# A change to a kernel

A Trainium2 kernel in Tile. Each change is traced through the code before it is run; then its result is given, and at the end why.

## The inputs

From the reference program:

~~~python
D_MODEL = 2048
BATCH = 1
SEQ = 256
DEPTH = 2
DEC_BATCH = 8
DEC_SEQ = 1
PAST_LEN = 1024
PAGE_SIZE = 128
MIX_WIDTH = D_MODEL
N_MEM = 256
MEM_HEADS = 4
MEM_HD = 128
MEM_Q_DIM = MEM_HEADS * MEM_HD
WINDOW = 128
SWA_HD = 64
SWA_Q_HEADS = (MIX_WIDTH - MEM_Q_DIM) // SWA_HD
SWA_KV_HEADS = 4
SWA_GROUP = SWA_Q_HEADS // SWA_KV_HEADS
SWA_Q_DIM = SWA_Q_HEADS * SWA_HD
SWA_KV_DIM = SWA_KV_HEADS * SWA_HD
N_BUCKETS = 32
MAX_DISTANCE = WINDOW
HG_DK = 128
HG_DV = 128
HG_HEADS = (MIX_WIDTH - MEM_Q_DIM) // HG_DV
HG_K_DIM = HG_HEADS * HG_DK
HG_V_DIM = HG_HEADS * HG_DV
HG_CHUNK = 64
N_SWA_LAYERS = (DEPTH + 1) // 2
N_HG_LAYERS = DEPTH // 2
SWA_SPLITS = (SWA_Q_DIM, SWA_KV_DIM, SWA_KV_DIM, MEM_Q_DIM, MIX_WIDTH)
HG_SPLITS = (HG_K_DIM, HG_K_DIM, HG_V_DIM, MEM_Q_DIM, MIX_WIDTH)
DEEPNORM_ALPHA = (2.0 * DEPTH) ** 0.25
DEEPNORM_BETA = (8.0 * DEPTH) ** -0.25
LN_EPS = 1e-5
RMS_EPS = 1e-6
kernel_name = 'swa_sink_hgrn2_memxattn_hybrid_step'
def setup_inputs(seed: int = 0) -> dict:
    key = jax.random.key(seed)
    ks = jax.random.split(key, 20)
    def nrm(k, shape, scale=1.0):
        return jax.random.normal(k, shape, jnp.float32) * scale
    win_buf = min(WINDOW, PAST_LEN)
    d_in = D_MODEL ** -0.5
    return {
        'x_prompt': nrm(ks[0], (BATCH, SEQ, D_MODEL)),
        'x_sample': nrm(ks[1], (DEC_BATCH, DEC_SEQ, D_MODEL)),
        'cache_mem_k': nrm(ks[2], (DEPTH, DEC_BATCH, N_MEM, MEM_HEADS, MEM_HD)),
        'cache_mem_v': nrm(ks[3], (DEPTH, DEC_BATCH, N_MEM, MEM_HEADS, MEM_HD)),
        'cache_swa_k': nrm(ks[4], (N_SWA_LAYERS, DEC_BATCH, win_buf, SWA_KV_HEADS, SWA_HD)),
        'cache_swa_v': nrm(ks[5], (N_SWA_LAYERS, DEC_BATCH, win_buf, SWA_KV_HEADS, SWA_HD)),
        'state_hgrn': nrm(ks[6], (N_HG_LAYERS, DEC_BATCH, HG_HEADS, HG_DK, HG_DV), 0.5),
        'mem_prompt': nrm(ks[7], (BATCH, N_MEM, D_MODEL)),
        'rel_bias': nrm(ks[8], (N_BUCKETS, SWA_Q_HEADS), 0.5),
        'swa_w_in': nrm(ks[9], (N_SWA_LAYERS, D_MODEL, sum(SWA_SPLITS)), d_in),
        'swa_sinks': nrm(ks[10], (N_SWA_LAYERS, SWA_Q_HEADS), 0.5),
        'hg_w_in': nrm(ks[11], (N_HG_LAYERS, D_MODEL, sum(HG_SPLITS)), d_in),
        'hg_lb_logits': nrm(ks[12], (DEPTH, HG_K_DIM)),
        'hg_norm_w': 1.0 + nrm(ks[13], (N_HG_LAYERS, HG_V_DIM), 0.02),
        'w_mem_k': nrm(ks[14], (DEPTH, D_MODEL, MEM_Q_DIM), d_in),
        'w_mem_v': nrm(ks[15], (DEPTH, D_MODEL, MEM_Q_DIM), d_in),
        'w_out': nrm(ks[16], (DEPTH, MIX_WIDTH, D_MODEL), DEEPNORM_BETA * MIX_WIDTH ** -0.5),
        'ln_w': 1.0 + nrm(ks[17], (DEPTH, D_MODEL), 0.02),
        'ln_b': nrm(ks[18], (DEPTH, D_MODEL), 0.02),
    }
def setup_inputs(seed=0):
    import zlib
    import numpy as np
    out = dict(_drawn_inputs(seed))
    spreads = {}
    factors = {'cache_mem_k': 4.951,
     'cache_mem_v': 3.771,
     'rel_bias': 3.549,
     'swa_sinks': 8.0,
     'hg_norm_w': 8.0}
    for name, (base, spread) in spreads.items():
        noise = np.random.default_rng([zlib.crc32(name.encode()), seed]).standard_normal(out[name].shape)
        drawn = base * np.exp(spread * noise) if base else spread * noise
        out[name] = jnp.asarray(drawn.astype(out[name].dtype))
    for name, factor in factors.items():
        out[name] = (out[name] * factor).astype(out[name].dtype)
    return out
~~~

## The kernel

This version passes the check below. Parts that the changes do not touch are left out, as marked.

~~~python
import math
from collections import deque
from contextlib import ExitStack, nullcontext
import numpy as np
import concourse.bass as bass
import concourse.tile as tile
from concourse import mybir
from concourse._compat import with_exitstack
F32 = mybir.dt.float32
F16 = mybir.dt.float16
I32 = mybir.dt.int32
AF = mybir.ActivationFunctionType
ALU = mybir.AluOpType
AX = mybir.AxisListType
P = 128
NC = 16
TP = 256
TS = 8
T = TP + TS
NQ = 12
WARM = 7
TA = 176
TB = T - TA
NSPLIT = 8
GR = 4
LROW = P * 287 + 32
NM = 4
HD = 12
NG1 = 8
LATER = tuple(range(6, HD))
SW = 1024.0
SA = 8.0
SP = 1024.0
SK = 2048.0
CP = 1.0 / (SW * SA)
CSWA = 0.125 / (SA * SA)
CMEM = (128.0 ** -0.5) / (SA * SA)
MASKED = -1.0e30
ALPHA = 4.0 ** 0.25
LN_EPS = 1e-5
RMS_EPS = 1e-6
HALVES = ((0, slice(0, 64), slice(64, P)), (1, slice(64, P), slice(0, 64)))
LEVELS = (1, 2, 4, 8, 16, 32, 64)
KEPT = P // 2 + 2 * TS
NMASK = (len(LEVELS) - 1) * 64
SM_LB = 0
SM_NORM = SM_LB + 2 * HD
SM_LNW = SM_NORM + HD
SM_LNB = SM_LNW + 2 * NC
SM_SINK = SM_LNB + 2 * NC
SM_N = SM_SINK + 26
class Stream:
    def __init__(self, nc, pool, nraw, nsplit):
        self.nc, self.pool = nc, pool
        self.nraw, self.nsplit = nraw, nsplit
        self.units = []
        self.raw = {}
        self.hl = {}
    def add(self, src, fn, scale=SW, pre=None, split=True, whole=False, home=None):
        self.units.append((src, fn, scale, pre, split, split and not whole, home))
    def parts(self, i):
        n = 4 if i == 0 else 2 if i < 4 else 1
        src = self.units[i][0]
        if isinstance(src, list):
            return [None]
        w = src.shape[1] // n
        return [slice(k * w, (k + 1) * w) for k in range(n)]
    def load(self, i):
        t = self.pool.tile([P, 2048], F32, tag="raw", name=f"raw{i}", bufs=self.nraw)
        for k, s in enumerate(self.parts(i)):
            if s is None:
                for home, src in self.units[i][0]:
                    self.nc.sync.dma_start(home(t), src)
                continue
            self.nc.sync.dma_start(t[:, s], self.units[i][0][:, s])
            if i < 4:
                self.after_load(i, k)
        self.raw[i] = t
    def prep(self, i):
        _, _, scale, _, split, _, home = self.units[i]
        raw = self.raw[i]
        if not split:
            self.hl[i] = raw
            return
        if home:
            hl = home(i)
        else:
            hl = self.pool.tile([P, 2, 2048], F16, tag="hl", name=f"hl{i}", bufs=self.nsplit)
        for k, s in enumerate(self.parts(i)):
            if i < 4:
                self.before_split(i, k)
# ... lines 92 to 98 left out
    def run(self, pump):
        n = len(self.units)
        loaded = prepped = 0
        free = 0
        def loads():
            nonlocal loaded
            while loaded < n and loaded < free + self.nraw:
                self.load(loaded)
                loaded += 1
        loads()
        for i in range(n):
            while prepped < min(loaded, i + self.nsplit):
                self.prep(prepped)
                if self.units[prepped][5] and free == prepped:
                    free += 1
                prepped += 1
                loads()
            self.units[i][1](self.hl.pop(i))
            del self.raw[i]
            while free < prepped and (free <= i or self.units[free][5]):
                free += 1
            loads()
            pump(i)
            if prepped < n and self.units[prepped][3] is not None:
                self.units[prepped][3](self.raw[prepped])
@with_exitstack
def trunk_kernel(
# ... lines 126 to 130 left out
    w_in0: bass.AP,
    w_in1: bass.AP,
    w_mk: bass.AP,
    w_mv: bass.AP,
    w_o: bass.AP,
    c_mk: bass.AP,
    c_mv: bass.AP,
    c_sk: bass.AP,
    c_sv: bass.AP,
    state: bass.AP,
    small: bass.AP,
    relb: bass.AP,
# ... lines 143 to 156 left out
):
    nc = tc.nc
    mm = nc.tensor.matmul
    cp = ctx.enter_context(tc.tile_pool(name="cp", bufs=1))
    ps = ctx.enter_context(tc.tile_pool(name="ps", bufs=1, space=bass.MemoryType.PSUM))
    dp = ctx.enter_context(tc.tile_pool(name="dp", bufs=1, space=bass.MemoryType.DRAM))
    def bank(tag, bufs, name):
        return ps.tile([P, 512], F32, tag=tag, name=name, bufs=bufs)
    stream = Stream(nc, cp, 4, 4)
    xres = cp.tile([P, NC, T], F32, name="xres")
    small_t = cp.tile([P, SM_N], F32, name="small_t")
    nc.gpsimd.dma_start(small_t, small)
    ident = cp.tile([P, P], F32, name="ident")
    nc.gpsimd.dma_start(ident, ident_d)
    ident16 = cp.tile([P, P], F16, name="ident16")
    l0 = ExitStack()
    pm = l0.enter_context(tc.tile_pool(name="pm", bufs=1))
    rel_t = pm.tile([33, 24], F32, name="rel_t")
    nc.gpsimd.memset(rel_t[32:33], MASKED)
    nc.gpsimd.dma_start(rel_t[0:32], relb)
    oneh_t = cp.tile([33, 383 + P], F32, tag="ms", name="oneh_t", bufs=2)
    nc.scalar.dma_start(oneh_t, onehot_d)
    sinks_t = small_t[: TS * NQ, SM_SINK + 24 :]
    ones_ln = cp.tile([P, P], F32, name="ones_ln")
    nc.vector.memset(ones_ln, 1.0 / 2048.0)
    nones = cp.tile([P, P], F32, name="nones")
    nc.gpsimd.memset(nones, -1.0 / P)
    ones_rms = cp.tile([P, P], F32, name="ones_rms")
    nc.vector.memset(ones_rms, 1.0 / 128.0)
    eps_rms = cp.tile([P, 1], F32, name="eps_rms")
    nc.vector.memset(eps_rms, RMS_EPS)
    nsink = pm.tile([P, 24], F32, name="nsink")
    nsinks = pm.tile([TS * NQ, 2], F32, name="nsinks")
    lb = cp.tile([P, HD], F32, name="lb")
    hl_lb = cp.tile([P, 4, HD], F32, name="hl_lb")
    lbw = cp.tile([P, 4, HD], F32, name="lbw")
    l_t = cp.tile([24, 383], F32, tag="ms", name="l_t", bufs=2)
    l_d = dp.tile([24, LROW], F32, name="l_d")[:, :]
    bias_s = pm.tile([P, 2, NQ], F32, name="bias_s")
    kept = {pi: dp.tile([P, 2, KEPT], F32, name=f"kept{pi}") for pi in sorted({h // 2 for h in LATER})}
    def small_work():
        with ExitStack() as behind:
            for first in (*stream.settled, first_mm[0]):
                behind.enter_context(tc.issue_after(first.ins))
            small_ops()
    def small_ops():
        nc.vector.tensor_copy(ident16, ident)
        nc.vector.tensor_scalar_mul(nsink, small_t[:, SM_SINK : SM_SINK + 24], -1.0)
        nc.vector.tensor_scalar_mul(nsinks, sinks_t, -1.0)
        lg = small_t[:, SM_LB : SM_LB + 2 * HD].rearrange("p (l h) -> p l h", l=2)
        nc.vector.tensor_tensor(lbw[:, 0], lg[:, 0], lg[:, 1], op=ALU.max)
        for l in range(2):
# ... lines 209 to 226 left out
    def split_all(items, scale):
        for hi, _, src in items:
            nc.scalar.activation(hi, src, AF.Copy, scale=scale)
        for hi, lo, src in items:
            nc.vector.scalar_tensor_tensor(lo, src, scale, hi, op0=ALU.mult, op1=ALU.subtract)
    def split_from(dst_hi, dst_lo, src, scale):
        split_all([(dst_hi, dst_lo, src)], scale)
    xhl = cp.tile([P, 2, NC, T], F16, name="xhl")
    mhl = pm.tile([P, 2, NC, TP], F16, name="mhl")
    mix = cp.tile([P, NC, T], F32, name="mix")
    bhl = mix.bitcast(F16).rearrange("p c (s t) -> p s c t", s=2)
    mqhl = cp.tile([P, 2, NM, T], F16, name="mqhl")
    mkhl = cp.tile([P, 2, NM, TP], F16, name="mkhl")
    mvhl = cp.tile([P, 2, 2, 512], F16, name="mvhl")
    def x_part(i, k):
        return slice(k, k + 1) if i == 0 else slice(4 * i + 2 * k, 4 * i + 2 * k + 2)
    def load_x(i, k):
        c = x_part(i, k)
        nc.sync.dma_start(xres[:, c], xT[:, c])
    def split_x(i, k):
        c = x_part(i, k)
        split_from(xhl[:, 0, c], xhl[:, 1, c], xres[:, c], SA)
    stream.after_load, stream.before_split = load_x, split_x
    warm = cp.tile([P, 512], F16, tag="ms", name="warm", bufs=2)
    nc.vector.memset(warm, 0.0)
    for i in range(WARM):
        heat = mm(bank("pv", 1, f"warm{i}"), warm[:, :P], warm, start=True, stop=True)
    side = deque()
    def pump(n):
        for _ in range(n):
            while side:
                try:
                    next(side[0])
                    break
                except StopIteration:
                    side.popleft()
            if not side:
                return
    def drain():
        while side:
            for _ in side.popleft():
                pass
    first_mm = []
    def passes(out, lhs, rhs, start, stop):
        mm(out, lhs(0), rhs(0), start=start, stop=False)
        mm(out, lhs(0), rhs(1), start=False, stop=False)
        return mm(out, lhs(1), rhs(0), start=False, stop=stop)
    def proj(hl, src, n, name, cols=slice(None), tag="pj"):
        w = hl.rearrange("p s (c f) -> p s c f", c=NC)
        pt = bank(tag, 2, name)
        for c in range(NC):
            passes(pt[:, :n], lambda s: w[:, s, c], lambda s: src[:, s, c, cols], c == 0, c == NC - 1)
        return pt[:, :n]
    p0 = l0.enter_context(tc.tile_pool(name="p0", bufs=1))
    qst = p0.tile([P, NQ, 2, TP], F16, name="qst")
    qss = p0.tile([P, 2, NQ, TS], F16, name="qss")
    kf = p0.tile([P, 2, T], F32, name="kf")
    kst = p0.tile([P, 2, 2, 2, TP], F16, name="kst")
    vf = p0.tile([P, 2, T], F32, name="vf")
    vhl = p0.tile([P, 2, 2, 256], F16, name="vhl")
    vsn = p0.tile([TS, 256], F32, name="vsn")
    tbias = {}
    def spread_bias(g):
        dst = bass.AP(tensor=l_d.tensor, offset=l_d.offset + g * 32 * 287, ap=[[LROW, 24], [288, 32], [1, 287]])
        src = l_t[:, 96 - 32 * g : 383 - 32 * g].unsqueeze(1).to_broadcast([24, 32, 287])
        nc.gpsimd.dma_start(dst, src)
    def load_bias(j):
        if j < NQ and j not in tbias:
            t = p0.tile([P, 2, 256], F32, tag="tb", name=f"tb{j}", bufs=2)
            src = bass.AP(tensor=l_d.tensor, offset=l_d.offset + 2 * j * LROW + 31, ap=[[287, P], [LROW, 2], [1, 256]])
            nc.sync.dma_start(t, src)
            tbias[j] = t
# ... lines 299 to 321 left out
    def k_done(p, pt):
        nc.scalar.activation(kf[:, p], pt, AF.Copy, scale=CP)
        split_all([(kst[own, 0, p, a], kst[own, 1, p, a], pt[own, :TP]) for a, own, _ in HALVES], 1.0 / SW)
        for a, own, other in HALVES:
            nc.vector.tensor_copy(kst[other, :, p, a], kst[own, :, p, a])
        if p == 1:
            nc.gpsimd.dma_start(kp_o, kf[:, :, P:TP])
    def v_done(p, pt):
        nc.scalar.activation(vf[:, p], pt, AF.Copy, scale=CP)
        if p == 1:
            nc.gpsimd.dma_start(vp_o, vf[:, :, P:TP])
    def v_rows(p):
        f = slice(p * P, (p + 1) * P)
        pt = bank("pt", 2, f"vt{p}")
        for n in range(2):
            nc.tensor.transpose(pt[:, n * P : (n + 1) * P], vf[:, p, n * P : (n + 1) * P], ident)
        nc.tensor.transpose(pt[:TS, 256:384], vf[:, p, TP:T], ident)
        src = pt[:, :256].rearrange("p (n f) -> p n f", n=2)
        split_from(vhl[:, 0, :, f], vhl[:, 1, :, f], src, SA)
        nc.vector.tensor_copy(vsn[:, f], pt[:TS, 256:384])
    def q_unit(j):
        def fn(hl):
            load_bias(j)
            load_bias(j + 1)
            pt = proj(hl, xhl, T, f"q{j}")
            halves = [(qst[own, j, a], qst[other, j, a], pt[own, :TP]) for a, own, other in HALVES]
            split_all(halves + [(qss[:, 0, j], qss[:, 1, j], pt[:, TP:T])], 1.0 / SW)
            side.append(swa_side(j))
        return fn
    def swa_side(j):
        pr = j // 6
        tb = tbias.pop(j)
        s = p0.tile([P, 2, 384], F32, tag="s", name=f"s{j}", bufs=2)
        nm = p0.tile([P, 2, 2], F32, tag="nm", name=f"nm{j}", bufs=2)
        z = p0.tile([P, 2, 2], F32, tag="z", name=f"z{j}", bufs=2)
        es = p0.tile([P, 2, 2], F32, tag="es", name=f"es{j}", bufs=2)
# ... lines 358 to 393 left out
        for a in range(2):
            phl[a] = p0.tile([P, 2, 384], F16, tag="phl", name=f"phl{j}_{a}", bufs=2)
# ... lines 396 to 412 left out
        o = p0.tile([P, 2, 2, 64], F32, tag="ob", name=f"ob{j}", bufs=1)
        nc.vector.tensor_tensor(o, pov, z.rearrange("p a n -> p n a").unsqueeze(3).to_broadcast([P, 2, 2, 64]), op=ALU.mult)
        def turn():
            for n in range(2):
                nc.tensor.transpose(po[:, TP + n * P : TP + (n + 1) * P], o[:, n].rearrange("p a d -> p (a d)"), ident)
            nc.scalar.activation(mix[:, j, :TP], po[:, TP:], AF.Copy, scale=1.0 / (SA * SP))
            done[0].add(j)
# ... lines 420 to 424 left out
    def finish():
        while turns:
            turns.pop()()
    pss = {}
    def sk_pre(raw):
        v = raw.rearrange("p (r b k) -> p r b k", r=2, b=TS)
        nc.vector.tensor_copy(v[:, :, :, 0], kf[:, :, TP:T])
        nc.gpsimd.dma_start(ks_o, raw)
    def sk_unit(hl):
# ... lines 434 to 447 left out
        st = p0.tile([P, 2, TS, NQ], F32, name="st_s")
# ... lines 449 to 455 left out
        R = TS * NQ
# ... lines 457 to 459 left out
        rows = p0.tile([R, 2, P], F32, tag="s", name="rows_sb", bufs=2)
        nm = p0.tile([R, 2], F32, name="nm_s")
        z = p0.tile([R, 2], F32, name="z_s")
        es = p0.tile([R, 2], F32, name="es_s")
# ... lines 464 to 477 left out
        phl = p0.tile([P, 2, 2, R], F16, name="phl_s")
# ... lines 479 to 481 left out
    def sv_pre(raw):
        v = raw.rearrange("p (b f) -> p b f", b=TS)
        for b in range(TS):
            nc.gpsimd.dma_start(v[0:1, b], vsn[b : b + 1])
        nc.gpsimd.dma_start(vs_o, raw)
    def sv_unit(hl):
# ... lines 488 to 505 left out
        done[0].add("swa")
    def mq_unit(h):
        def fn(hl):
            pt = proj(hl, xhl, T, f"mq{h}")
            split_from(mqhl[:, 0, h], mqhl[:, 1, h], pt, 1.0 / SW)
        return fn
    def mk_unit(l, h):
        def fn(hl):
            pt = proj(hl, mhl, TP, f"mk{l}{h}")
            f = cp.tile([P, TP], F32, tag="ms", name=f"mkf{l}{h}", bufs=2)
            nc.scalar.activation(f, pt, AF.Copy, scale=CP)
            nc.gpsimd.dma_start(mk_o[l, :, h], f)
            split_from(mkhl[:, 0, h], mkhl[:, 1, h], pt, 1.0 / SW)
        return fn
    mvp = {}
    def mv_unit(l, t):
        def fn(hl):
# ... lines 523 to 533 left out
            if t == 3:
                for m in range(2):
                    f = cp.tile([P, 512], F32, tag="ms", name=f"mvf{l}{m}", bufs=2)
# ... lines 537 to 540 left out
    def memp_side(l, h):
        sc = bank("sc", 2, f"msc{l}{h}")
        s = cp.tile([P, 2, TP], F32, tag="ms", name=f"ms{l}{h}", bufs=2)
        nm = cp.tile([P, 2], F32, tag="mnm", name=f"mnm{l}{h}", bufs=2)
        z = cp.tile([P, 2], F32, tag="mz", name=f"mz{l}{h}", bufs=2)
        scv = sc.rearrange("p (n m) -> p n m", n=2)
        for n in range(2):
            passes(scv[:, n], lambda i: mqhl[:, i, h, n * P : (n + 1) * P], lambda i: mkhl[:, i, h], True, True)
        nc.vector.tensor_reduce(nm, scv, axis=AX.X, op=ALU.max, negate=True)
        nc.vector.tensor_scalar_mul(nm, nm, CMEM)
        for n in range(2):
            nc.scalar.activation(s[:, n], scv[:, n], AF.Exp, bias=nm[:, n : n + 1], scale=CMEM, accum_out=z[:, n : n + 1])
        nc.vector.reciprocal(z, z)
        for n in range(2):
            nc.vector.tensor_scalar_mul(s[:, n], s[:, n], z[:, n : n + 1])
        yield
        pt = bank("pt", 2, f"mpt{l}{h}")
        for m in range(2):
            for n in range(2):
                nc.tensor.transpose(pt[:, m * 256 + n * P : m * 256 + (n + 1) * P], s[:, n, m * P : (m + 1) * P], ident)
        phl = cp.tile([P, 2, 512], F16, tag="mphl", name=f"mphl{l}{h}", bufs=2)
        split_from(phl[:, 0], phl[:, 1], pt, SP)
        po = bank("pv", 1, f"mpo{l}{h}")
        for m in range(2):
            passes(
                po[:, :TP],
                lambda i: mvhl[:, i, m, h * P : (h + 1) * P],
                lambda i: phl[:, i, m * 256 : (m + 1) * 256],
                m == 0,
                m == 1,
            )
        nc.scalar.activation(mix[:, NQ + h, :TP], po[:, :TP], AF.Copy, scale=1.0 / (SA * SP))
        done[l].add(NQ + h)
        yield
    mst = {}
    def ck_unit(l, t):
        def fn(hl):
            v = hl.rearrange("p s (b h m) -> p s b h m", b=2, h=NM)
# ... lines 579 to 592 left out
    def mems_soft(l):
        R = TS * NM
        sv = mst["s"][:, :128].rearrange("p (r s) -> p r s", s=2)
        st = cp.tile([P, 2 * R], F32, tag="mst", name=f"mst{l}")
# ... lines 597 to 600 left out
        rows = cp.tile([R, TP], F32, tag="mrows", name=f"mrows{l}")
        nm = cp.tile([R, 1], F32, tag="mrnm", name=f"mrnm{l}")
        z = cp.tile([R, 1], F32, tag="mrz", name=f"mrz{l}")
# ... lines 604 to 611 left out
        phl = cp.tile([P, 2 * R, 2], F16, tag="msphl", name=f"msphl{l}")
        split_from(phl[:, :, 0], phl[:, :, 1], pb[:, : 2 * R], SP)
        mst["p"] = phl
    def cv_unit(l, t):
        def fn(hl):
            v = hl.rearrange("p s (b m f) -> p s b m f", b=2, m=2)
            R = TS * NM
# ... lines 619 to 630 left out
            if t == 3:
                so = cp.tile([P, NM, TS], F32, tag="mso", name=f"msos{l}")
# ... lines 633 to 636 left out
    def gate_unit(l, j):
        def fn(hl):
            pt = proj(hl, xhl, T, f"g{l}{j}")
            a = cp.tile([P, T], F32, tag="sil", name=f"sil{l}{j}", bufs=3)
            silu2(a, pt)
            fin[l].append((a, j))
            if len(fin[l]) >= 3:
                gate_fin(l)
        return fn
    fin = {0: deque(), 1: deque()}
    done = {0: set(), 1: set()}
    def gate_fin(l):
        a, j = fin[l].popleft()
        while j not in done[l]:
            pump(1)
        assert (("swa" if l == 0 else j) if j < NQ else "mem") in done[l]
        gate_by(a, mix[:, j], j)
    def gate_by(a, b, j):
        nc.vector.scalar_tensor_tensor(a, a, 0.5 * CP * SA, b, op0=ALU.mult, op1=ALU.mult)
        nc.scalar.activation(bhl[:, 0, j], a, AF.Copy)
        nc.vector.tensor_tensor(bhl[:, 1, j], a, bhl[:, 0, j], op=ALU.subtract)
    def silu2(out, pt):
        nc.scalar.activation(out, pt, AF.Tanh, scale=0.5 * CP)
        nc.vector.scalar_tensor_tensor(out, out, 1.0, pt, op0=ALU.add, op1=ALU.mult)
    acc, steps = {}, {}
    room = xhl.bitcast(F32).rearrange("p s c t -> p (s c t)")
    def out_part(l, i, hl, cols, tag="pj", first=False):
        n = len(range(*cols.indices(T)))
        pt = proj(hl, bhl, n, f"o{l}{i}_{cols.start}", cols, tag)
        with tc.high_priority(400) if first else nullcontext():
            residual(l, i, cols, n, pt)
    def residual(l, i, cols, n, pt):
# ... lines 669 to 679 left out
        else:
            sq = cp.tile([P, T], F32, tag="sq", name=f"sq{l}{i}_{cols.start}", bufs=2)
# ... lines 682 to 688 left out
    def out_unit(l, i):
        def fn(hl):
            if i == 0:
                drain()
                while fin[l]:
                    gate_fin(l)
                for s in range(2):
                    acc[s] = cp.tile([P, T], F32, tag="mphl", name=f"acc{l}{s}", bufs=2)
            if l == 0 or i < NC - NSPLIT:
                out_part(l, i, hl, slice(0, T))
            else:
                held[i] = hl
                out_part(l, i, hl, slice(0, TA))
            if i == NC - 1:
                if l == 0:
                    side.append(layer_norm())
                else:
                    finish_tokens()
        return fn
    held = {}
    H2 = {}
    def hold(i):
        if "p" not in H2:
            l1.close()
            H2["p"] = l2.enter_context(tc.tile_pool(name="p2", bufs=1))
        return H2["p"].tile([P, 2, 2048], F16, tag="held", name=f"held{i}", bufs=NSPLIT)
# ... lines 715 to 736 left out
    def ln_scalars(l, i):
        k = l * NC + i
        return (small_t[:, o + k : o + k + 1] for o in (SM_LNW, SM_LNB))
    def layer_norm():
        def homes(k):
            tags = ("mean", "sil", 3), ("rstd", "sil", 3), ("r0", "sq", 2)
            return [cp.tile([P, T], F32, tag=tag, name=f"{n}{k}", bufs=bufs) for n, tag, bufs in tags]
# ... lines 744 to 756 left out
        def homes(n, at):
            return lambda k: [room[:, at + j * n : at + (j + 1) * n] for j in range(3)]
        def spread(t, n):
            return t.unsqueeze(1).to_broadcast([P, GR, n])
        def group(g):
            return slice(g * GR, (g + 1) * GR)
        first, rest = slice(0, TA), slice(TA, T)
        mean, rstd = norm_factors(1, first, homes(TA, NC * TB))
        def first_group(g, summed, squared):
            z = xres[:, group(g), first]
            nc.vector.tensor_tensor(z, z, spread(mean, TA), op=ALU.subtract)
            with tc.issue_after(summed.ins):
                nc.vector.tensor_tensor(z, z, spread(rstd, TA), op=ALU.mult)
            with tc.issue_after(squared.ins):
                for i in range(g * GR, (g + 1) * GR):
                    w, b = ln_scalars(1, i)
                    nc.scalar.activation(xres[:, i, first], xres[:, i, first], AF.Identity, bias=b, scale=w)
            nc.sync.dma_start(ya_o[:, group(g)], z)
# ... lines 775 to 782 left out
        def centre(mean, var):
            for g in centred:
                tc.keep_in_program_order(mm(centred[g], ident, xres[:, group(g), rest], start=True, stop=False))
            for g in centred:
                mm(centred[g], nones, spread(mean, TB), start=False, stop=True)
            with tc.issue_after(var.ins):
                for g in range(half):
                    z = xres[:, group(g), rest]
                    nc.vector.tensor_tensor(z, z, spread(mean, TB), op=ALU.subtract)
# ... lines 792 to 803 left out
    def mem_unit(q):
        def fn(raw):
            v = raw.rearrange("p (c m) -> p c m", c=8)
            split_from(mhl[:, 0, 8 * q : 8 * q + 8], mhl[:, 1, 8 * q : 8 * q + 8], v, SA)
        return fn
    NB0 = {"q": 0, "mq": 12, "g": 16}
    NB1 = {"q": 0, "f": 12, "v": 24, "mq": 36, "g": 40}
    def wb(w, i):
        return w[i].rearrange("p c f -> p (c f)")
    for g in range(4):
        stream.add(w_kv[:, g], kv_unit(g))
    for j in range(NQ):
        stream.add(wb(w_in0, NB0["q"] + j), q_unit(j))
        if j in (6, 9):
            q = (j - 6) // 3
            stream.add(memT[:, 8 * q : 8 * q + 8].rearrange("p c m -> p (c m)"), mem_unit(q), split=False)
    for h in range(NM):
        stream.add(wb(w_in0, NB0["mq"] + h), mq_unit(h))
        if h == 0:
            stream.add(c_sk, sk_unit, SA, sk_pre)
    for h in range(NM):
        stream.add(wb(w_mk[0], h), mk_unit(0, h))
        if h == 1:
            stream.add(c_sv, sv_unit, SA, sv_pre)
    for t in range(4):
        stream.add(wb(w_mv[0], t), mv_unit(0, t))
    def with_side(fn, gens):
        def f(hl):
            fn(hl)
            side.extend(g() for g in gens)
        return f
    n_mem0 = len(stream.units)
    stream.units[n_mem0 - 1] = (
        stream.units[n_mem0 - 1][0],
        with_side(stream.units[n_mem0 - 1][1], [lambda h=h: memp_side(0, h) for h in range(NM)]),
        *stream.units[n_mem0 - 1][2:],
    )
    gates = {0: [lambda j=j: stream.add(wb(w_in0, NB0["g"] + j), gate_unit(0, j)) for j in range(NC)]}
    gates[0][0]()
    gates[0][1]()
    for t in range(4):
        stream.add(c_mk[0, t], ck_unit(0, t), SA)
        gates[0][2 + t]()
    gates[0][6]()
    for t in range(4):
        stream.add(c_mv[0, t], cv_unit(0, t), SA)
        gates[0][7 + t]()
    for j in range(11, NC):
        gates[0][j]()
    for i in range(NC):
        stream.add(wb(w_o[0], i), out_unit(0, i))
    for h in range(NM):
        stream.add(wb(w_mk[1], h), mk_unit(1, h))
    for t in range(4):
        stream.add(wb(w_mv[1], t), mv_unit(1, t))
    l1 = ExitStack()
    l2 = ExitStack()
    H = {}
    def open_l1():
        l0.close()
        p1 = l1.enter_context(tc.tile_pool(name="p1", bufs=1))
        H["p"] = p1
        H["mask"] = p1.tile([P, NMASK], I32, name="mask_t")
        nc.gpsimd.dma_start(H["mask"], mask_d)
        H["sel"] = p1.tile([P, TS, P], F16, name="sel_t")
        nc.gpsimd.dma_start(H["sel"], sel_d)
        H["qk"] = [p1.tile([P, 2, 2, 2, TP], F16, name=f"qk16_{i}") for i in range(4)]
        H["ones"] = p1.tile([P, P], F16, name="ones16")
        nc.gpsimd.memset(H["ones"], 0.125)
        H["vs"] = [p1.tile([P, P], F16, name=f"vs{i}") for i in range(2)]
        for t in [*(t[:, :, 1] for t in H["qk"]), *H["vs"]]:
            nc.gpsimd.memset(t, 0.0)
    def f_unit(h):
        def fn(hl):
            if h == 0:
                drain()
                open_l1()
            p1 = H["p"]
            pt = proj(hl, xhl, T, f"f{h}")
            i = h % 2
            if i == 0:
                cur["fg"] = p1.tile([P, 2, T], F32, tag="fg", name=f"fg{h}", bufs=2)
                cur["qk"] = p1.tile([P, 2, 2, TP], F32, tag="qk32", name=f"qk32_{h}", bufs=2)
                cur["kk"] = p1.tile([P, 2, TS], F32, tag="kk", name=f"kk{h}", bufs=2)
                cur["ks8"] = p1.tile([P, 2, TS], F32, tag="ks8", name=f"ks8{h}", bufs=2)
            fg, kk, ks8 = cur["fg"][:, i], cur["kk"][:, i], cur["ks8"][:, i]
            th = p1.tile([P, T], F32, tag="th", name=f"th{h}", bufs=2)
            nc.scalar.activation(th, pt, AF.Tanh, scale=0.5 * CP)
            half, mid, half_k, nhalf_k = (hl_lb[:, k, h : h + 1] for k in range(4))
            nc.scalar.activation(fg, th, AF.Identity, bias=mid, scale=half)
            nc.scalar.activation(cur["qk"][:, 1, i], th[:, :TP], AF.Identity, bias=half_k, scale=nhalf_k)
            nc.scalar.activation(kk, th[:, TP:T], AF.Identity, bias=half_k, scale=nhalf_k)
            nc.vector.tensor_scalar_mul(ks8, kk, 1.0 / (SA * SK))
        return fn
    cur = {}
    def hq_unit(h):
        def fn(hl):
            p1 = H["p"]
            pt = proj(hl, xhl, T, f"hq{h}")
            if h % 2 == 0:
                cur["q"] = p1.tile([P, 2, T], F32, tag="hq", name=f"hqs{h}", bufs=2)
            silu2(cur["q"][:, h % 2], pt)
            if h % 2 == 1:
                side.append(hg_side(h // 2, cur["q"], cur["vn"], cur["fg"], cur["qk"]))
        return fn
    later, due = [], []
    def hv_unit(h):
        def fn(hl):
            p1 = H["p"]
            i = h % 2
            pt = proj(hl, xhl, T, f"hv{h}")
            if i == 0:
                cur["vn"] = p1.tile([P, 2, 2, P], F32, tag="vn", name=f"vn{h}", bufs=2)
                cur["vr"] = p1.tile([P, 2, KEPT], F32, tag="vr", name=f"vr{h}", bufs=2)
                cur["vt"] = p1.tile([P, 2, T], F32, tag="vt", name=f"hvt{h}", bufs=1)
            vt = cur["vt"][:, i]
            vs = H["vs"][i]
            nc.scalar.activation(vt, pt, AF.Copy, scale=CP)
            split_from(vs[:, :TS], vs[:, TS : 2 * TS], pt[:, TP:T], 1.0 / SW)
            vn, vr = cur["vn"], cur["vr"]
            later.append(lambda: hv_rows(h, vt, vs, vn, vr))
        return fn
    def hv_rows(h, vt, vs, vn, vr):
        i = h % 2
        pt = bank("pt", 2, f"hvp{h}")
        for c in range(2):
            nc.tensor.transpose(pt[:, c * P : (c + 1) * P], vt[:, c * P : (c + 1) * P], ident)
        nc.scalar.activation(vn[:, i].rearrange("p c v -> p (c v)"), pt[:, :256], AF.Copy)
        p16 = ps.tile([P, P], F16, tag="pt", name=f"hvr{h}", bufs=2)
        nc.tensor.transpose(p16, vs, ident16)
        nc.vector.tensor_copy(vr[:, i, : P // 2].bitcast(F16), p16)
    def early_gate(j):
        def fn(hl):
            silu2(mix[:, j], proj(hl, xhl, T, f"g1{j}"))
        return fn
    osb = {}
    def halves_of(t, h):
        a, n = t[:, 0, 0, h : h + 1], TP // (2 * h)
        inner = [[TP, 2], [2, n]] if h == 1 else [[2 * h, 2 * n], [1, h]]
        return bass.AP(tensor=a.tensor, offset=a.offset, ap=[list(a.ap[0]), [2 * TP - h, 2], *inner])
    def hg_side(pi, q, vn, fg, qk):
        p1, mask = H["p"], H["mask"]
        h0 = 2 * pi
        qa, K = qk[:, 0], qk[:, 1]
        Q = q[:, :, :TP]
        st = p1.tile([P, 4, P], F32, tag="st", name=f"st{pi}", bufs=1)
        prod = p1.tile([P, 2 * TP], F32, tag="prod", name=f"prod{pi}", bufs=1)
        f = fg[:, :, :TP].rearrange("p i (n s) -> p i n s", s=2)
        off = 0
        def prepare(h):
# ... lines 954 to 964 left out
            if h < 64:
                nc.vector.tensor_tensor(nxt, f[:, :, :, 0], f[:, :, :, 1], op=ALU.mult)
            else:
                nc.vector.scalar_tensor_tensor(nxt, f[:, :, :, 0], 1.0 / SK, f[:, :, :, 1], op0=ALU.mult, op1=ALU.mult)
            off += 2 * n
# ... lines 970 to 972 left out
        def products(h, sc):
            t = H["qk"][LEVELS.index(h) % 4]
            q5 = t[:, :, 0].rearrange("p l i (c n s t) -> p l i c n s t", c=2, s=2, t=h)
            for hc in range(4):
                i, c = hc // 2, hc % 2
                passes(
                    sc[:, hc * 64 : (hc + 1) * 64],
                    lambda s: t[:, s, 1, i, c * P : (c + 1) * P],
                    lambda s: q5[:, s, i, c, :, 1],
                    True,
                    True,
                )
        def keep(h, sc):
            li = LEVELS.index(h)
            mk = mask[:, li * 64 : (li + 1) * 64].rearrange("p (n t) -> p n t", t=h).unsqueeze(1)
            nc.vector.copy_predicated(
                st.rearrange("p a (n s t) -> p a n s t", s=2, t=h)[:, :, :, 1],
                mk.to_broadcast([P, 4, 64 // h, h]),
                sc.rearrange("p (a n t) -> p a n t", a=4, t=h),
            )
        pd = bank("sc", 2, f"hd{pi}")
        for hc in range(4):
            i, s = hc // 2, slice((hc % 2) * P, (hc % 2 + 1) * P)
# ... lines 996 to 1008 left out
        for now, ahead in (((1, 2), (4, 8)), ((4, 8), (16, 32)), ((16, 32), (64,))):
            sc = bank("sc", 2, f"hs{pi}_{now[0]}")
            halves = [(h, sc[:, 256 * k : 256 * k + 256]) for k, h in enumerate(now)]
            for h, half in halves:
                products(h, half)
# ... lines 1014 to 1017 left out
            for h in ahead[1:]:
                prepare(h)
                yield
        sc = bank("sc", 2, f"hs{pi}_64")
        products(64, sc[:, :256])
        nc.scalar.activation(st[:64, :, 64:], sc[:64, :256].rearrange("p (a t) -> p a t", a=4), AF.Copy)
        eg = nxt[:, :, 1]
        qe = qa[:, :, P:TP]
        pk = bank("pt", 2, f"pk{pi}")
        for hc in range(4):
            nc.tensor.transpose(pk[:, hc * P : (hc + 1) * P], K[:, hc // 2, (hc % 2) * P : (hc % 2 + 1) * P], ident)
        kn = p1.tile([P, 4, P], F32, tag="kn", name=f"kn{pi}", bufs=1)
        nc.scalar.activation(kn.rearrange("p a k -> p (a k)"), pk, AF.Copy, scale=1.0 / SK)
        yield
        pu = bank("pt", 2, f"pu{pi}")
        for hc in range(4):
            mm(pu[:, hc * P : (hc + 1) * P], kn[:, hc], vn[:, hc // 2, hc % 2], start=True, stop=True)
        puv = pu.rearrange("p (i c v) -> p i c v", i=2, c=2)
        s1 = p1.tile([P, 2, P], F32, tag="s1", name=f"s1{pi}", bufs=2)
        s2 = p1.tile([P, 2, P], F32, tag="s2", name=f"s2{pi}", bufs=2)
# ... lines 1038 to 1041 left out
        yield
        po = bank("pv", 1, f"hpo{pi}")
        for i in range(2):
            mm(po[:, i * TP : i * TP + P], vn[:, i, 0], st[:, 2 * i], start=True, stop=True)
            mm(po[:, i * TP + P : (i + 1) * TP], vn[:, i, 1], st[:, 2 * i + 1], start=True, stop=False)
            mm(po[:, i * TP + P : (i + 1) * TP], s1[:, i], qe[:, i], start=False, stop=True)
        o = osb[pi]
        nc.scalar.activation(o[:, :, :TP], po.rearrange("p (i t) -> p i t", i=2), AF.Copy, scale=0.5 * CP)
        sqs = []
        for i in range(2):
            sq = p1.tile([P, T], F32, tag="osq", name=f"osq{pi}{i}", bufs=2)
            nc.scalar.activation(sq, o[:, i], AF.Square)
            sqs.append(sq)
        yield
        for i, sq in enumerate(sqs):
            pm = bank("sc", 2, f"rms{pi}{i}")
            mm(pm[:, :T], ones_rms, sq, start=True, stop=True)
            logs = nc.scalar.activation(sq, pm[:, :T], AF.Ln, bias=eps_rms)
        for i, sq in enumerate(sqs):
            with tc.issue_after(logs.ins):
                nc.scalar.activation(sq, sq, AF.Exp, scale=-0.5)
            h = h0 + i
            scaled = mix[:, h] if h >= NG1 else sq
            nc.vector.scalar_tensor_tensor(
                scaled, o[:, i], small_t[:, SM_NORM + h : SM_NORM + h + 1], sq, op0=ALU.mult, op1=ALU.mult
            )
            if h < NG1:
                gate_by(sq, mix[:, h], h)
            done[1].add(h)
        yield
    def update(h, R, vr, fgs, ks8, sel):
        for g in range(2):
            pvb = bank("pt", 2, f"vb{h}{g}")
            for bb in range(4):
                mm(pvb[:, bb * P : (bb + 1) * P], sel[:, 4 * g + bb], vr, start=True, stop=True)
            for bb in range(4):
                b = 4 * g + bb
                s = R[:, b]
                nc.scalar.activation(s, s, AF.Copy, scale=fgs[:, b : b + 1])
                nc.vector.scalar_tensor_tensor(
                    s, pvb[:, bb * P : (bb + 1) * P], ks8[:, b : b + 1], s, op0=ALU.mult, op1=ALU.add
                )
        nc.gpsimd.dma_start(ss_o[h // 2, :, h % 2 * TS * P : (h % 2 + 1) * TS * P], R.rearrange("p b v -> p (b v)"))
    late_sel = []
    def update_unit(h):
        def fn(raw):
            if not late_sel:
                late_sel.append(cp.tile([P, TS, P], F16, tag="ms", name="late_sel", bufs=2))
                nc.sync.dma_start(late_sel[0], sel_d)
            R = raw[:, : TS * P].rearrange("p (b v) -> p b v", b=TS)
            k = raw[:, TS * P : TS * P + KEPT]
            update(h, R, k[:, : P // 2].bitcast(F16), k[:, P // 2 : P // 2 + TS], k[:, P // 2 + TS :], late_sel[0])
        return fn
    def state_unit(h):
        def fn(hl):
            p1 = H["p"]
            pi, i = h // 2, h % 2
            raw = stream.raw[state_at[h]][:, : TS * P]
            R = raw.rearrange("p (b v) -> p b v", b=TS)
            v = hl[:, :, : TS * P].rearrange("p s (b v) -> p s b v", b=TS)
            vr, fgs, ks8 = cur["vr"][:, i, : P // 2].bitcast(F16), cur["fg"][:, i, TP:T], cur["ks8"][:, i]
            qs, vts = (cur[n][:, i, TP:T] for n in ("q", "vt"))
            ks = cur["kk"][:, i]
            if i == 0:
                osb[pi] = p1.tile([P, 2, T], F32, tag="osb", name=f"osb{pi}", bufs=2)
            qk = p1.tile([P, TS], F32, tag="qk", name=f"qk{h}", bufs=2)
            qf = p1.tile([P, TS], F32, tag="qf", name=f"qf{h}", bufs=2)
            qfh = p1.tile([P, TS, 2], F16, tag="qfh", name=f"qfh{h}", bufs=2)
            nc.vector.scalar_tensor_tensor(qf, qs, SA * 0.5 * CP, fgs, op0=ALU.mult, op1=ALU.mult)
            nc.vector.scalar_tensor_tensor(qk, qs, 8.0 * 0.5 * CP / SK, ks, op0=ALU.mult, op1=ALU.mult)
            qkh = p1.tile([P, 2, TS], F16, tag="qkh", name=f"qkh{h}", bufs=2)
            nc.scalar.activation(qkh[:, 0], qk, AF.Copy)
            nc.vector.tensor_tensor(qkh[:, 1], qk, qkh[:, 0], op=ALU.subtract)
            nc.scalar.activation(qfh[:, :, 0], qf, AF.Copy)
            nc.vector.tensor_tensor(qfh[:, :, 1], qf, qfh[:, :, 0], op=ALU.subtract)
            po = bank("ms", 1, f"hos{h}")
            pov = po[:, : 2 * TS].rearrange("p (b s) -> p b s", s=2)
            for b in range(TS):
                mm(pov[:, b], v[:, 0, b], qfh[:, b], start=True, stop=False)
                mm(pov[:, b, 0:1], v[:, 1, b], qfh[:, b, 0:1], start=False, stop=True)
            pq = po[:, 2 * TS : 3 * TS]
            for s in range(2):
                mm(pq, H["ones"], qkh[:, s], start=s == 0, stop=s == 1)
            nc.vector.tensor_reduce(qf, pov, axis=AX.X, op=ALU.add)
            nc.vector.tensor_tensor(qk, pq, vts, op=ALU.mult)
            nc.vector.scalar_tensor_tensor(osb[pi][:, i, TP:T], qf, 1.0 / (SA * SA), qk, op0=ALU.mult, op1=ALU.add)
            if h in LATER:
                tail = cur["vr"][:, i, P // 2 :]
                nc.vector.tensor_copy(tail[:, :TS], fgs)
                nc.vector.tensor_copy(tail[:, TS:], ks8)
                nc.gpsimd.dma_start(kept[pi][:, i], cur["vr"][:, i])
                return
            update(h, R, vr, fgs, ks8, H["sel"])
        return fn
    state_at = {}
    for pi in range(HD // 2):
        for part, unit in (("f", f_unit), ("v", hv_unit)):
            for i in range(2):
                stream.add(wb(w_in1, NB1[part] + 2 * pi + i), unit(2 * pi + i))
        for h in (2 * pi, 2 * pi + 1):
            stream.add(wb(w_in1, NB1["q"] + h), hq_unit(h))
            state_at[h] = len(stream.units)
            stream.add(state[pi][:, (h % 2) * TS * P : (h % 2 + 1) * TS * P], state_unit(h), SA, whole=h not in LATER)
            if h < NG1:
                stream.add(wb(w_in1, NB1["g"] + h), early_gate(h))
    for h in range(NM):
        stream.add(wb(w_in1, NB1["mq"] + h), mq_unit(h))
    def mem1_sides(fn):
        return with_side(fn, [lambda h=h: memp_side(1, h) for h in range(NM)])
    u = stream.units[-1]
    stream.units[-1] = (u[0], mem1_sides(u[1]), *u[2:])
    def g1(j):
        stream.add(wb(w_in1, NB1["g"] + j), gate_unit(1, j))
    late = deque(range(NG1, NC))
    for n, (c, unit, t) in enumerate([(c_mk, ck_unit, t) for t in range(4)] + [(c_mv, cv_unit, t) for t in range(4)]):
        stream.add(c[1, t], unit(1, t), SA)
        if late and (late[0] < NQ or n == 7 or late[0] < NQ + 2 and n > 3):
            g1(late.popleft())
    while late:
        g1(late.popleft())
    for i in range(NC):
        stream.add(wb(w_o[1], i), out_unit(1, i), home=hold if i >= NC - NSPLIT else None)
        if i % 2 == 0 and i // 2 < len(LATER):
            h = LATER[i // 2]
            srcs = [
                (lambda t: t[:, : TS * P], state[h // 2][:, (h % 2) * TS * P : (h % 2 + 1) * TS * P]),
                (lambda t: t[:, TS * P : TS * P + KEPT], kept[h // 2][:, h % 2]),
            ]
            stream.add(srcs, update_unit(h), split=False)
    def after(i):
        if i == 1:
            small_work()
        if i == 4:
            for p in range(2):
                v_rows(p)
# ... lines 1177 to 1185 left out
def _swa_heads():
    out = []
    for j in range(NQ):
        for a in range(2):
            out.append((2 * (j // 6) + a) * 6 + j % 6)
    return out
def _bucket(d):
    n = np.maximum(d, 0)
    nf = np.maximum(n, 1).astype(np.float32)
    big = 16 + (np.log(nf / np.float32(16)) / np.float32(math.log(8.0)) * np.float32(16)).astype(np.int32)
    return np.where(n < 16, n, np.minimum(big, 31))
def _constants():
# ... lines 1198 to 1207 left out
    m = np.zeros((P, NMASK), np.int32)
    for i, h in enumerate(LEVELS[:-1]):
        col = np.arange(64)
        t = (col // h) * 2 * h + h + col % h
# ... lines 1212 to 1219 left out
def _blocks(w):
    k, n = w.shape
    return np.ascontiguousarray(w.reshape(k // P, P, n // P, P).transpose(2, 1, 0, 3))
def layout(x):
# ... lines 1224 to 1233 left out
    a["w_in0"] = _blocks(np.concatenate([w[:, hcols], w[:, 2048:2560], w[:, 2560:][:, perm]], 1))
    a["w_in1"] = _blocks(x["hg_w_in"][0])
    a["w_mk"] = np.stack([_blocks(x["w_mem_k"][l]) for l in range(2)])
    a["w_mv"] = x["w_mem_v"].reshape(2, 4, 4, P, 512).transpose(0, 1, 3, 2, 4)
    a["w_o"] = np.stack([_blocks(x["w_out"][0][perm]), _blocks(x["w_out"][1])])
    ck = x["cache_mem_k"].reshape(2, 4, 2, 256, 4, 128)
    a["c_mk"] = ck.transpose(0, 1, 5, 2, 4, 3).reshape(2, 4, P, 2048)
    cv = x["cache_mem_v"].reshape(2, 4, 2, 2, 128, 512)
    a["c_mv"] = cv.transpose(0, 1, 4, 2, 3, 5).reshape(2, 4, P, 2048)
    sk = x["cache_swa_k"][0].reshape(8, 128, 2, 2, 64)
    a["c_sk"] = sk.transpose(3, 4, 2, 0, 1).reshape(P, 2048)
    a["c_sv"] = x["cache_swa_v"][0].reshape(8, 128, 256).transpose(1, 0, 2).reshape(P, 2048)
    st = x["state_hgrn"][0].reshape(8, 6, 2, 128, 128)
    a["state"] = st.transpose(1, 3, 2, 0, 4).reshape(6, P, 2048)
    lbl = x["hg_lb_logits"].reshape(2, HD, P).transpose(2, 0, 1).reshape(P, 2 * HD)
    nw = x["hg_norm_w"][0].reshape(HD, P).T
    lnw = x["ln_w"].reshape(2, NC, P).transpose(2, 0, 1).reshape(P, 2 * NC)
    lnb = x["ln_b"].reshape(2, NC, P).transpose(2, 0, 1).reshape(P, 2 * NC)
    sinks = x["swa_sinks"][0][heads]
    rows = np.resize(sinks.reshape(NQ, 2), (P, 2))
    a["small"] = np.concatenate([lbl, nw, lnw, lnb, np.broadcast_to(sinks, (P, 24)), rows], 1)
    a["relb"] = x["rel_bias"][:, heads]
    a.update(_constants())
    return {k: np.ascontiguousarray(v) for k, v in a.items()}
OUTS = {
    "ya": (P, NC, TA),
    "yb": (P, NC, TB),
    "mk": (2, P, NM, TP),
    "mv": (2, P, 2, 512),
    "kp": (P, 2, P),
    "vp": (P, 2, P),
    "sp": (P, HD, P),
    "ks": (P, 2048),
    "vs": (P, 2048),
    "ss": (6, P, 2048),
}
def unlayout(r):
# ... lines 1271 to 1274 left out
    def tk(a):
        return a.transpose(2, 1, 0).reshape(1, 1, P, 4, 64)
    sp = r["sp"].transpose(1, 0, 2)[None, None]
    ks = r["ks"].reshape(2, 64, 2, 8, P)[..., order].transpose(3, 4, 2, 0, 1).reshape(1, 8, P, 4, 64)
    vs = r["vs"].reshape(P, 8, 4, 64)[order].transpose(1, 0, 2, 3)[None]
    ss = r["ss"].reshape(6, P, 2, 8, P).transpose(3, 0, 2, 1, 4).reshape(1, 8, HD, P, P)
    outs = (y[None, :TP], y[TP:, None], mk, mv, tk(r["kp"]), tk(r["vp"]), sp, ks, vs, ss)
    return tuple(np.ascontiguousarray(o) for o in outs)
INS = [
    "xT", "memT", "w_kv", "w_in0", "w_in1", "w_mk", "w_mv", "w_o", "c_mk", "c_mv", "c_sk", "c_sv",
    "state", "small", "relb", "ident", "onehot", "mask", "sel",
]
def kernel(**inputs):
# ... lines 1288 to 1292 left out
    data = layout(inputs)
    for name in INS:
        a = data[name]
        arrays[f"in_{name}"] = a
        args.append(nc.dram_tensor(f"in_{name}", a.shape, mybir.dt.from_np(a.dtype), kind="ExternalInput").ap())
    for name, shape in OUTS.items():
        args.append(nc.dram_tensor(f"out_{name}", shape, F32, kind="ExternalOutput").ap())
# ... lines 1300 to 1304 left out
~~~

## The check

Each version is built for the chip and then run in the instruction-level simulator with its race detector on. The run must end, and the outputs must be finite and agree with the reference within bounds. A version can fail by a data race, a semaphore race, a deadlock, NaN or inf, wrong values, a read of memory that it has not written, or a refusal by the build. The simulator fills memory that was never written with NaN and refuses most reads of bytes that still belong to an earlier tile. Tile gives a tile its slot at its first write; tiles of one tag take their slots in the order in which the code first writes them, while other ready work may be reordered; a deadlock over slots is found when the kernel is built.

## Change 1, to the kernel above

~~~diff
--- before.py
+++ after.py
@@ -26,8 +26,8 @@
 LROW = P * 287 + 32
 NM = 4
 HD = 12
-NG1 = 8
-LATER = tuple(range(6, HD))
+EARLY = (0, 2, 3, 6)
+LATER = tuple(range(4, HD))
 SW = 1024.0
 SA = 8.0
 SP = 1024.0
@@ -1061,11 +1061,11 @@
             with tc.issue_after(logs.ins):
                 nc.scalar.activation(sq, sq, AF.Exp, scale=-0.5)
             h = h0 + i
-            scaled = mix[:, h] if h >= NG1 else sq
+            scaled = sq if h in EARLY else mix[:, h]
             nc.vector.scalar_tensor_tensor(
                 scaled, o[:, i], small_t[:, SM_NORM + h : SM_NORM + h + 1], sq, op0=ALU.mult, op1=ALU.mult
             )
-            if h < NG1:
+            if h in EARLY:
                 gate_by(sq, mix[:, h], h)
             done[1].add(h)
         yield
@@ -1134,31 +1134,50 @@
             update(h, R, vr, fgs, ks8, H["sel"])
         return fn
     state_at = {}
-    for pi in range(HD // 2):
+    def w1(part, i, fn):
+        stream.add(wb(w_in1, NB1[part] + i), fn)
+    def state_of(h):
+        state_at[h] = len(stream.units)
+        stream.add(state[h // 2][:, (h % 2) * TS * P : (h % 2 + 1) * TS * P], state_unit(h), SA, whole=h not in LATER)
+    def gate_of(h):
+        w1("g", h, early_gate(h) if h in EARLY else gate_unit(1, h))
+    def cache(c, unit, t):
+        stream.add(c[1, t], unit(1, t), SA)
+    def mem1_sides(fn):
+        return with_side(fn, [lambda h=h: memp_side(1, h) for h in range(NM)])
+    w1("f", 0, f_unit(0))
+    for h in range(NM):
+        w1("mq", h, mem1_sides(mq_unit(h)) if h == NM - 1 else mq_unit(h))
+    cache(c_mk, ck_unit, 0)
+    w1("f", 1, f_unit(1))
+    cache(c_mk, ck_unit, 1)
+    cache(c_mk, ck_unit, 2)
+    w1("v", 0, hv_unit(0))
+    cache(c_mk, ck_unit, 3)
+    w1("v", 1, hv_unit(1))
+    w1("q", 0, hq_unit(0))
+    cache(c_mv, cv_unit, 0)
+    cache(c_mv, cv_unit, 1)
+    gate_of(0)
+    cache(c_mv, cv_unit, 2)
+    cache(c_mv, cv_unit, 3)
+    w1("q", 1, hq_unit(1))
+    state_of(0)
+    w1("f", 2, f_unit(2))
+    state_of(1)
+    for pi in range(1, HD // 2):
         for part, unit in (("f", f_unit), ("v", hv_unit)):
             for i in range(2):
-                stream.add(wb(w_in1, NB1[part] + 2 * pi + i), unit(2 * pi + i))
+                if pi > 1 or (part, i) != ("f", 0):
+                    w1(part, 2 * pi + i, unit(2 * pi + i))
         for h in (2 * pi, 2 * pi + 1):
-            stream.add(wb(w_in1, NB1["q"] + h), hq_unit(h))
-            state_at[h] = len(stream.units)
-            stream.add(state[pi][:, (h % 2) * TS * P : (h % 2 + 1) * TS * P], state_unit(h), SA, whole=h not in LATER)
-            if h < NG1:
-                stream.add(wb(w_in1, NB1["g"] + h), early_gate(h))
-    for h in range(NM):
-        stream.add(wb(w_in1, NB1["mq"] + h), mq_unit(h))
-    def mem1_sides(fn):
-        return with_side(fn, [lambda h=h: memp_side(1, h) for h in range(NM)])
-    u = stream.units[-1]
-    stream.units[-1] = (u[0], mem1_sides(u[1]), *u[2:])
-    def g1(j):
-        stream.add(wb(w_in1, NB1["g"] + j), gate_unit(1, j))
-    late = deque(range(NG1, NC))
-    for n, (c, unit, t) in enumerate([(c_mk, ck_unit, t) for t in range(4)] + [(c_mv, cv_unit, t) for t in range(4)]):
-        stream.add(c[1, t], unit(1, t), SA)
-        if late and (late[0] < NQ or n == 7 or late[0] < NQ + 2 and n > 3):
-            g1(late.popleft())
-    while late:
-        g1(late.popleft())
+            w1("q", h, hq_unit(h))
+            state_of(h)
+            if h in EARLY:
+                gate_of(h)
+    last = (HD - 2, HD - 1)
+    for j in [j for j in range(NC) if j not in EARLY and j not in last] + list(last):
+        gate_of(j)
     for i in range(NC):
         stream.add(wb(w_o[1], i), out_unit(1, i), home=hold if i >= NC - NSPLIT else None)
         if i % 2 == 0 and i // 2 < len(LATER):
~~~

### Trace

1. The diff, hunk by hunk.
 - Constants: `NG1 = 8` goes, `EARLY = (0, 2, 3, 6)` arrives, and `LATER` grows from 6..11 to 4..11. This touches the `kept` DRAM tiles, the `whole` flag of the state units, and the number of `update_unit` entries.
 - End of `hg_side`: the choice between `sq` and `mix[:, h]`, and the `gate_by` call, now test `h in EARLY`. This touches `mix`, `bhl` and `done[1]`.
 - Stream order of layer 1: helpers `w1`, `state_of`, `gate_of` and `cache` appear. The memory queries and caches move into pair 0, `f` of head 2 moves ahead of the state of head 1, and the late gates get a new order. This touches the `cur` tiles (`fg`, `qk32`, `kk`, `ks8`, `hq`, `vn`, `vr`, `vt`), `mqhl`, `mst`, PSUM tag `ms` and `fin[1]`.

2. `LATER`. `kept = {pi: ... for pi in sorted({h // 2 for h in LATER})}` gives pi 2, 3, 4, 5, with both heads of each pair in `LATER`, so `kept[pi][:, i]` exists and is written for i = 0 and 1. The final loop adds an update when `i % 2 == 0 and i // 2 < len(LATER)`. With length 8 this holds for i = 0, 2, ..., 14, giving heads 4, ..., 11. All eight fit into the 16 output units. `ss_o` gets heads 0..3 from `state_unit` and 4..11 from `update_unit`, so every half is written once. The raw tile of an update unit holds 1024 + 80 words, below 2048.

3. `EARLY` in `hg_side`. For h in 0, 2, 3, 6 the product goes to `sq`, and `gate_by(sq, mix[:, h], h)` needs `mix[:, h]` filled by `early_gate(h)`. `gate_of(0)` stands before `w1("q", 1, ...)`, which is what appends `hg_side(0, ...)`, so the write for head 0 precedes the read. For head 2 the gate follows its state and precedes `q` of head 3. Head 3's gate comes two units after the append of `hg_side(1, ...)`, the same spacing that odd head 3 had before. The pumping amount inside `after` is left out; nothing printed moves it. Head 6 is like head 2.

4. The other gates. The list is 1, 4, 5, 7, 8, 9, 12, 13, 14, 15, 10, 11. Together with `EARLY` that is 4 + 12 = 16 columns, each once. `gate_fin` pops a gate and loops `while j not in done[l]: pump(1)`. For j = 1 the entry comes from `hg_side(0, ...)`, long since queued. For j = 12 it comes from `memp_side(1, 0)`, queued by the unit for mq 3. For 10 and 11 it comes from `hg_side(5, ...)`, queued at q 11, before any of these gates. No endless loop follows. The assertion on "mem" depends on `cv_unit`, whose lines are partly left out; its four units now come earlier, which can only help.

5. Memory attention moved to the start of layer 1. Does `mq_unit` read `xhl` before the layer norm has rewritten it? `f_unit(0)` stays first and runs `drain()`, which leaves nothing of `layer_norm()` untraced, then `open_l1()`. Only then come the four `mq_unit` entries. `mkhl` and `mvhl` are filled by `mk_unit(1, h)` and `mv_unit(1, t)` before `f_unit(0)`. Writers precede readers. `ck_unit` needs `mqhl`, complete after mq 3, and the first cache unit follows it.

6. PSUM tag `ms`, one buffer, is taken by `state_unit` through `bank("ms", 1, ...)`. The cache units may use that tag too; their lines are left out. All eight cache units precede `state_of(0)`, so the printed order sets no cache unit between two state units.

7. The `cur` dictionary. In trace order pair 0 is: f0, mq0..3, caches, f1, caches, v0, cache, v1, q0, caches, g0, caches, q1, state 0, **f2**, **state 1**. Tiles of pair 0 are made in f0 (`fg0`, `qk32_0`, `kk0`, `ks80`), v0 (`vn0`, `vr0`, `hvt0`) and q0 (`hqs0`). f1 has i = 1 and fills the second halves of the f0 tiles. q1 passes `cur["fg"]` and `cur["qk"]` of pair 0 into `hg_side` as arguments, so that generator keeps the right tiles. `state_unit(0)` reads index 0 of `fg0`, `kk0` and `ks80`, all written in f0.

8. Next unit, f2: h = 2, i = 0, so `cur["fg"] = p1.tile([P, 2, T], F32, tag="fg", name=f"fg{h}", bufs=2)` runs, and likewise `cur["kk"]` and `cur["ks8"]`. After this, `cur["fg"]` is `fg2`. The unit writes `fg, kk, ks8 = cur["fg"][:, i], ...` with i = 0 only.

9. Then `state_unit(1)`: pi = 0, i = 1. Are its operands captured when the unit is added, or looked up when it runs? The lines stand inside `fn(hl)`: `vr, fgs, ks8 = cur["vr"][:, i, : P // 2].bitcast(F16), cur["fg"][:, i, TP:T], cur["ks8"][:, i]` and `ks = cur["kk"][:, i]`. `run` calls `self.units[i][1](self.hl.pop(i))` strictly in index order, so the lookup happens after f2. `vr`, `q` and `vt` are still pair 0, since v2 and q2 come later. But `fgs` is `fg2[:, 1, 256:264]`, `ks8` is `ks82[:, 1]` and `ks` is `kk2[:, 1]`.

10. Who writes those bytes under those tiles? Only `f_unit(3)`, i = 1, writes half 1 of pair 1, and f3 comes after state 1: the loop over pi = 1 skips `("f", 0)` and begins with f3. So at state 1 half 1 of `fg2`, `kk2` and `ks82` has no writer. The first reader is `nc.vector.scalar_tensor_tensor(qf, qs, SA * 0.5 * CP, fgs, ...)`. With `bufs=2` the pair 1 tiles take the second slot of each tag, unused so far in `p1`; its bytes come from the space that `l0.close()` freed, or were never written at all.

11. Could an ordering edge save it? Tile draws its own data dependencies only to accesses traced earlier, and f3's write is traced later, so it becomes a write after this read. The same happens with `ks` in the `qk` line and with `update(h, R, vr, fgs, ks8, H["sel"])`, as head 1 is not in `LATER`. The left-out lines of `after` are not known to touch `cur`.

12. The remaining pairs: for pi ≥ 2 all of f, f, v, v precede q and state, so `cur` is consistent. For pi = 1, f2's tiles persist in `cur` until f3 fills half 1, and v2 onward read properly.

13. Weighing. Steps 2 to 6 give no fault. Step 10 is certain on every schedule: head 1's state unit reads half 1 of pair 1's forget gate and key tiles before anything writes it. The expected report is a read of unwritten memory or of another tile's bytes. Should the slot be virgin memory and the read pass, NaN would follow in `ss` and `ya`/`yb`, which ranks second. The forecast is a failure by G.

Verdict before the run: it reads memory that it has not written, or goes out of bounds (chance of passing: 3 in 100).

### Result

The version read memory that it had not written, or went out of bounds.

~~~text
RuntimeError: Attempt to read data for sbuf tensor fg2_6927 (id: 464) accessed memory that's potentially conflicting with
  - qst_122 (line 281, id: 30)
~~~

## Trying a fix

Steps 9 and 10 found it: the refused read is of tile `fg2` (id 464), whose bytes still count as `qst` (id 30, created at line 281). A repair must give `state_unit(1)` its own pair's tiles while keeping head 2's `f` ahead of it.

~~~diff
--- before.py
+++ after.py
@@ -887,4 +887,5 @@
                 cur["kk"] = p1.tile([P, 2, TS], F32, tag="kk", name=f"kk{h}", bufs=2)
                 cur["ks8"] = p1.tile([P, 2, TS], F32, tag="ks8", name=f"ks8{h}", bufs=2)
+                cur[h // 2] = cur["fg"], cur["kk"], cur["ks8"]
             fg, kk, ks8 = cur["fg"][:, i], cur["kk"][:, i], cur["ks8"][:, i]
             th = p1.tile([P, T], F32, tag="th", name=f"th{h}", bufs=2)
@@ -1100,7 +1101,8 @@
             R = raw.rearrange("p (b v) -> p b v", b=TS)
             v = hl[:, :, : TS * P].rearrange("p s (b v) -> p s b v", b=TS)
-            vr, fgs, ks8 = cur["vr"][:, i, : P // 2].bitcast(F16), cur["fg"][:, i, TP:T], cur["ks8"][:, i]
+            pair_fg, pair_kk, pair_ks8 = cur[pi]
+            vr, fgs, ks8 = cur["vr"][:, i, : P // 2].bitcast(F16), pair_fg[:, i, TP:T], pair_ks8[:, i]
             qs, vts = (cur[n][:, i, TP:T] for n in ("q", "vt"))
-            ks = cur["kk"][:, i]
+            ks = pair_kk[:, i]
             if i == 0:
                 osb[pi] = p1.tile([P, 2, T], F32, tag="osb", name=f"osb{pi}", bufs=2)
~~~

Head 1 now reads half 1 of `fg0`, `kk0` and `ks80`, written by `f_unit(1)`. Pair 0 and pair 1 hold the two slots of each tag, and pair 2 is first written after `state_unit(1)` has been traced, so no extra slot is needed. `vr`, `hq` and `vt` still belong to pair 0 at that point. The remaining risk is a second fault in the moved memory units or in the left-out pumping lines, which the first fault would have hidden. Chance of passing: 84 in 100.

The patched version passed the check.

The pass confirms that `state_unit(1)` can run after `f_unit(2)` once its gate and key tiles are looked up by pair. The patch cures the fault, adds no ordering of its own and gives up no part of the change. The two hunks were run together only, and the patched version was not run on a chip. Another place to mend is the stream order: placing `w1("f", 2, f_unit(2))` after `state_of(1)`, at the price of that move.

## Why change 1 failed

`run` calls the units in index order, and a lookup of `cur["fg"]`, `cur["kk"]` or `cur["ks8"]` inside `fn(hl)` finds whatever the last `f_unit` with i = 0 bound. This rule comes from the code; the refusal comes from the message. Before the change, both states of a pair stood ahead of the next pair's first f unit. A chip would be harmed too (not run): by the code, head 1's state update would use bytes that are not its gate or keys.

The trace in hindsight. Steps 9 and 10 decided the case, and both hold. The result settles step 10's doubt about the bytes under the new slot: they had belonged to an earlier tile; the read was refused, so the NaN alternative of step 13 did not come first. That alternative also names one output too many: `state_unit` writes only the columns `TP:T` of `osb`, which by `TA = 176` belong to `yb`, so by the printed code NaN would reach `ss` and `yb` but not `ya`. The message names the gate tile alone; `kk2` and `ks82`, which the trace also blamed, stand on the code.

Steps 3, 4, 6 and 11 lean partly on left-out lines (`after`, `cv_unit`, the cache units' use of PSUM tag `ms`) and say so. The patched version keeps the whole reordering, `EARLY` and `LATER`, and passed, so none of them brought a second fault that the check reports.

To carry over. When stream units are reordered and a unit looks tiles up in a shared dictionary such as `cur` at run time, list which keys each unit rebinds, and check that every unit that needs the old tiles has already run or holds its own reference to them.
